# A change to a kernel

A Trainium2 kernel in Tile. Each change is traced through the code before it is run; then its result is given, and at the end why.

## The inputs

From the reference program:

~~~python
D_MODEL = 1024
BATCH = 1
SEQ = 1024
DEPTH = 1
HEAD_DIM = 64
RWKV_WIDTH = D_MODEL // 2
RWKV_HEADS = RWKV_WIDTH // HEAD_DIM
DECAY_LORA = 64
ICLR_LORA = 64
RWKV_GN_EPS = 64e-5
NSA_WIDTH = D_MODEL // 4
NSA_HEADS = NSA_WIDTH // HEAD_DIM
N_BRANCH = 3
CMP_BLOCK = 32
CMP_STRIDE = 16
SEL_BLOCK = 64
SEL_TOPK = 16
WINDOW = 512
MEM_LEN = 256
MEM_WIDTH = D_MODEL // 4
MEM_HEADS = 4
MEM_HEAD_DIM = MEM_WIDTH // MEM_HEADS
MIX_WIDTH = RWKV_WIDTH + NSA_WIDTH + MEM_WIDTH
ROPE_THETA = 500000.0
ROPE_DIM = HEAD_DIM // 4
Q_BLOCK = 128
NORM_EPS = 1e-6
NEG_INF = -1e30
FORCE_SCORE = 1e4
RWKV_SIZES = (RWKV_WIDTH, RWKV_WIDTH, RWKV_WIDTH, RWKV_WIDTH, DECAY_LORA, ICLR_LORA)
NSA_SIZES = (NSA_WIDTH, NSA_WIDTH, NSA_HEADS * N_BRANCH) + (HEAD_DIM,) * 6
MEM_SIZES = (MEM_WIDTH, MEM_WIDTH)
RWKV_COLS = sum(RWKV_SIZES)
NSA_COLS = sum(NSA_SIZES)
MEM_COLS = sum(MEM_SIZES)
IN_COLS = RWKV_COLS + NSA_COLS + MEM_COLS
RET_WIDTH = D_MODEL // 2
RET_HEADS = 4
CONV_GROUPS = 8
def setup_inputs(seed=0):
    out = dict(first_inputs(seed))
    for name, value in second_inputs(seed + 1).items():
        if name != "x":
            out[name + "_2"] = value
    return out
def setup_inputs(seed=0):
    import zlib
    import numpy as np
    out = dict(_drawn_inputs(seed))
    spreads = {}
    factors = {'rwkv_w_up': 8.0,
     'rwkv_ln_b': 4.623,
     'nsa_gate_b': 3.035,
     'ret_gn_w_2': 4.198,
     'norm2_w_2': 2.793,
     'router_g_b_2': 5.733,
     'router_e_b_2': 7.725,
     'final_norm_w_2': 2.856}
    for name, (base, spread) in spreads.items():
        noise = np.random.default_rng([zlib.crc32(name.encode()), seed]).standard_normal(out[name].shape)
        drawn = base * np.exp(spread * noise) if base else spread * noise
        out[name] = jnp.asarray(drawn.astype(out[name].dtype))
    for name, factor in factors.items():
        out[name] = (out[name] * factor).astype(out[name].dtype)
    return out
~~~

## The kernel

This version passes the check below. Parts that the changes do not touch are left out, as marked.

~~~python
import math
from contextlib import ExitStack
import numpy as np
import concourse.bass as bass
import concourse.tile as tile
from concourse import mybir
F32 = mybir.dt.float32
F32R = mybir.dt.float32r
BF = mybir.dt.bfloat16
I32 = mybir.dt.int32
U32 = mybir.dt.uint32
AF = mybir.ActivationFunctionType
OP = mybir.AluOpType
AX = mybir.AxisListType
PSUM = bass.MemoryType.PSUM
T, D, P = 1024, 1024, 128
NT = T // P
KD = D // P
EPS = 1e-6
GN_EPS = 64e-5
NEG = -1e30
CS = 64
NCH = T // CS
HS = 4
NE = 64
CAP = 64
NOV = 32
NCOL = P
NOSLOT = 4096
DR = D + 16
GAMMA = [1.0 - 2.0 ** (-5.0 - h) for h in range(HS)]
def _rope(theta, half, n):
    inv = np.float32(theta) ** (-np.arange(half, dtype=np.float32) / np.float32(half))
    ang = np.arange(n, dtype=np.float32)[:, None] * inv.astype(np.float32)[None, :]
    return np.cos(ang).astype(np.float32), np.sin(ang).astype(np.float32)
# ... lines 36 to 73 left out
_GROUPS = (("causal", "edge", "before", "ones"), ("ncos", "nsin", "tcos", "tsin", "tcaus", "gam"),
           ("iota", "slotv"))
_C = _constants()
_late = [k for g in _GROUPS for k in g]
_C = {**{k: v for k, v in _C.items() if k not in _late}, **{k: _C[k] for k in _late}}
_COFF = {}
# ... lines 80 to 83 left out
_GOFF = [_COFF[g[0]][0] for g in _GROUPS] + [_n]
CST = np.ascontiguousarray(np.concatenate(list(_C.values()), 1).astype(np.float32))
def body(tc, a, out, stop=None, dbg=None):
# ... lines 87 to 90 left out
    def pool(name, bufs, space=None, stack=None, **kw):
        if space is not None:
            kw["space"] = space
        if space is not bass.MemoryType.DRAM:
            kw["reuse_waits"] = "tile"
        return (stack or top).enter_context(tc.tile_pool(name=name, bufs=bufs, **kw))
    const = pool("const", 1)
    dram = pool("dram", 1, bass.MemoryType.DRAM)
    cur = {}
    def banks(stack, name, **tags):
        cur["pool"], cur["tags"] = pool(name, 1, PSUM, stack), tags
    def ps_tile(tag, name):
        n, b = cur["tags"][tag]
        return cur["pool"].tile([P, 512 * n], F32, tag=tag, bufs=b, name=name)
    def PS2(name):
        return ps_tile("p2", name)
    def P1(name):
        return ps_tile("p1", name)
    def Q1(name):
        return ps_tile("q1", name)
# ... lines 111 to 116 left out
    at = pool("at", 1, stack=s2, side="right")
    x0 = rw.tile([P, 3, D], F32, tag="E", name="x0")
    x0 = [x0[:, i] for i in range(3)] + [rw.tile([P, D], F32, tag="GT", name="x3")]
    cst = const.tile([P, _GOFF[0]], F32, name="cst")
# ... lines 121 to 123 left out
    def K(name):
        o, n = _COFF[name]
        return cst[:, o:o + n]
    def late(name):
        o, n = _COFF[name]
        return a["cst"][:, o:o + n]
    ident = K("ident")
    i64 = K("i64")
    maskb = const.tile([P, _GOFF[1] - _GOFF[0]], BF, name="maskb")
    causb, edgeb, beforeb, onesb = [maskb[:, x * P:(x + 1) * P] for x in range(4)]
    mhalf = const.tile([P, 64], F32, name="mhalf")
    nc.vector.memset(mhalf, -0.5)
    warm = const.tile([P, 1], F32, name="warm")
    nc.scalar.activation(warm, mhalf[:, 0:1], AF.Tanh)
    vec = const.tile([P, 224], F32, name="vec")
    nvec = [0]
    def vcol(n):
        nvec[0] += n
        return vec[:, nvec[0] - n:nvec[0]]
    def cols(src, n, eng=None):
        t = vcol(n)
        (eng or nc.gpsimd).dma_start(t, bass.AP(tensor=src.tensor, offset=src.offset, ap=[[1, P], [P, n]]),
                                     allow_slow_non_contiguous=True)
        return t
    def rsqrt(out_, in_, mul, add, tmp=None):
        n = 1
        for d in in_.shape[1:]:
            n *= d
        nc.vector.tensor_scalar(out_, in_, mul, add, op0=OP.mult, op1=OP.add)
        e = mhalf[0:in_.shape[0], :n]
        if len(in_.shape) > 2:
            e = e.rearrange("p (a b) -> p a b", a=in_.shape[1])
        nc.gpsimd.tensor_tensor(out_, out_, e, op=OP.pow)
    H2 = T // 2
    TH = NT // 2
    lohi = (slice(0, 64), slice(64, 128))
    ring = {"J": ["pj"], "V": ["v"]}
    turn = {"J": 0, "V": 0}
    def ring_tile(kind, name):
        turn[kind] += 1
        return ps_tile(ring[kind][turn[kind] % len(ring[kind])], name)
    def J1(name):
        return ring_tile("J", name)
    def V1(name):
        return ring_tile("V", name)
    def R1(name):
        return ps_tile("r", name)
    def S1(name):
        return ps_tile("s", name)
    def O1(name):
        return ps_tile("o", name)
    def load_w(src, parts, k0=0, kk=KD):
# ... lines 176 to 178 left out
        for h in range(2):
            hi, lo = [wp.tile([P, KD * P // 2], F32R, tag="w" + m, name="w" + m, bufs=4)[:, :g * n]
                      .rearrange("p (k n) -> p k n", k=g) for m in ("hi", "lo")]
            raw = wp.tile([P, KD * P // 2], F32, tag="wraw", name="wraw", bufs=4)[:, :g * n].rearrange("p (k n) -> p k n", k=g)
# ... lines 183 to 191 left out
    def row_rs(wk, xt, **kw):
        ss = wk.tile([P, 1], F32, tag="nss", name="nss", bufs=2)
        junk = wk.tile([P, D], BF, **{**dict(tag="junk", name="junk", bufs=1), **kw})
        nc.scalar.activation(junk, xt, AF.Square, accum_out=ss)
        rs = wk.tile([P, 1], F32, tag="nrs", name="nrs", bufs=2)
        rsqrt(rs, ss, 1.0 / D, EPS)
        return rs
    def row_gain(wk, name, src, bufs=1):
        t = wk.tile([P, D], F32, name=name, bufs=bufs)
        nc.sync.dma_start(t, bass.AP(tensor=src.tensor, offset=src.offset, ap=[[0, P], [1, D]]))
        return t
    def to_T(rows, hi, lo, gcol, t0=0):
        n = len(rows) * P
        t = slice(t0, t0 + n)
        for k in range(KD):
            pt = J1("ptr")
            for i, r in enumerate(rows):
                nc.tensor.transpose(pt[:, i * P:(i + 1) * P], r[:, k * P:(k + 1) * P], ident)
            nc.scalar.activation(hi[:, k, t], pt[:, 0:n], AF.Copy, scale=gcol[:, k:k + 1])
            nc.vector.scalar_tensor_tensor(lo[:, k, t], pt[:, 0:n], gcol[:, k:k + 1], hi[:, k, t].bitcast(F32),
                                           op0=OP.mult, op1=OP.subtract)
    first = []
    def proj(src, parts, hT=None):
        hT = hT or hTs
        n = sum(w for _, w in parts)
        ps = J1("pcm")
        for k, (wh, wl) in enumerate(first.pop() if first else load_w(src, parts)):
            for j, (w, h) in enumerate(((wh, hT[0]), (wh, hT[1]), (wl, hT[0]))):
                nc.tensor.matmul(ps[0:n], w, h[:, k], start=(k == 0 and j == 0), stop=(k == KD - 1 and j == 2))
        return ps[0:n]
# ... lines 222 to 227 left out
    def h_tiles(n=H2):
        return [hp.tile([P, KD, n], F32R, tag=f"h{m}", name=f"hT{m}") for m in "hl"]
    gcin = cols(a["norm_in_g"], KD, nc.scalar)
    memk = res.tile([P, 4, 256], F32R, name="memk")
    memv = res.tile([P, 2, 256], F32, name="memv")
    def norm_row(xt):
        nc.vector.tensor_scalar(xt, xt, row_rs(wk1, xt, tag="put", bufs=3), None, op0=OP.mult)
    def norm_in(src, n, gcol, hi, lo):
        for i in range(0, n, 2):
            rows = []
            for j in range(i, i + 2):
                xt = wk1.tile([P, D], F32, tag="xr", name="xr", bufs=2)
                nc.sync.dma_start(xt, src[j * P:(j + 1) * P, :])
                norm_row(xt)
                rows.append(xt)
            to_T(rows, hi, lo, gcol, i * P)
            yield 4
# ... lines 245 to 253 left out
    identb = const.tile([P, P], BF, name="identb")
    nc.vector.tensor_copy(identb, ident)
    mu = cols(a["rwkv_mu"], 17, nc.sync)
    omu = const.tile([P, 17], F32, name="omu")
# ... lines 258 to 266 left out
    hka = const.tile([P, 4], F32, name="hka")
    oka = const.tile([P, 4], F32, name="oka")
    PCa = const.tile([P, 4, NCH], F32, name="PCa")
    edge = const.tile([P, 17], F32, name="edge")
    d_AR = dram.tile([NCH, P, 4, 2, CS], F32, name="d_AR")
    d_BK = dram.tile([NT, P, 4, 2, P], F32, name="d_BK")
    d_VA = dram.tile([NCH, 2, CS, 2, 4, CS], F32, name="d_VA")
    d_gb = dram.tile([NT, P, 2, 4, P], F32, name="d_gb")
    d_y = dram.tile([KD, P, T], F32, name="d_y")
    ch = lambda z: z.rearrange("p (c t) -> p c t", t=CS)
    by_tile = lambda z: z.rearrange("p (n t) -> p n t", t=P)
    def tmp1(name, n=H2, bufs=1, tag=None):
        return wk1.tile([P, n], F32, tag=tag or name, name=name, bufs=bufs)
    def put():
        return tmp1("put", bufs=3)
    def mixed(H, c0, j, t):
        ps = proj(w_in, [(c0, P)])
        m = mu[:, j:j + 1]
        nc.scalar.activation(t, ps, AF.Copy, scale=omu[:, j:j + 1])
        nc.vector.scalar_tensor_tensor(t[:, 1:], ps[:, 0:H2 - 1], m, t[:, 1:], op0=OP.mult, op1=OP.add)
        if H:
            nc.vector.scalar_tensor_tensor(t[:, 0:1], edge[:, j:j + 1], m, t[:, 0:1], op0=OP.mult, op1=OP.add)
        else:
            nc.vector.tensor_copy(edge[:, j:j + 1], ps[:, H2 - 1:H2])
        return t
    def by_token(H, p, x, src):
        pt = V1("pvt")
        for i in range(TH):
            nc.tensor.transpose(pt[:, i * P:(i + 1) * P], src[:, i * P:(i + 1) * P], ident)
        s = put()
        nc.scalar.activation(s, pt, AF.Copy)
        for c in range(2):
            for h in range(2):
                nc.sync.dma_start(d_VA[8 * H + c:8 * H + 8:2, h, :, x, p].rearrange("n t v -> t n v"),
                                  s[lohi[c]].rearrange("t (n h v) -> t n h v", n=TH, h=2)[:, :, h])
    def derive(H, p, lora, tw, rest):
        ts = slice(TH * H, TH * H + TH)
        pc_ = slice(p * P, (p + 1) * P)
        tiles = [slice(i * P, (i + 1) * P) for i in range(TH)]
        up = wk1.tile([P, 2, P], F32, tag="up", name="lup", bufs=2)
# ... lines 307 to 318 left out
        nc.scalar.activation(th1, pz, AF.Tanh, scale=0.5)
# ... lines 320 to 322 left out
        Pw = wk1.tile([P, 16 + H2], F32, tag="Pw", name="Pw")[:, 0:8 * (CS + 1)].rearrange("p (c t) -> p c t", c=8)
# ... lines 324 to 329 left out
        nc.scalar.activation(Pi, pL, AF.Exp, scale=-1.0)
        nc.vector.tensor_copy(PCa[:, p, 8 * H:8 * H + 8], Pw[:, :, CS])
        kn = tmp1("kn")
        nc.scalar.activation(kn, k, AF.Square, scale=k_k[:, p:p + 1])
# ... lines 334 to 339 left out
        ri = wk1.tile([P, 8], F32, tag="ri", name="ri")
# ... lines 341 to 375 left out
        nc.scalar.activation(th, g, AF.Tanh, scale=0.5)
# ... lines 377 to 379 left out
        def bonus():
            pbn = V1("pbn")
            nc.tensor.matmul(pbn, K("hsum"), r, start=True, stop=True)
            o = put()
            nc.vector.tensor_tensor(o, pbn, v, op=OP.mult)
            nc.sync.dma_start(d_gb[ts, :, 1, p].rearrange("n q t -> q n t"), by_tile(o))
        rest.append(bonus)
    def rwkv_proj(H):
        lora = mixed(H, 2048, 16, tmp1("lora"))
        tw = wk1.tile([65, H2], F32, tag="tw", name="tw")
        nc.vector.memset(tw[64:65], 1.0)
        nc.scalar.activation(tw[0:64], lora[0:64], AF.Tanh)
        yield 5
        rest = []
        for p in range(4):
            yield from derive(H, p, lora, tw, rest)
        rest.pop()()
    N0 = 2176
    M0 = N0 + 908
    ksT = res.tile([P, T], F32R, name="ksT")
    kwT = res.tile([P, T], F32R, name="kwT")
    vsw = res.tile([P, NT, 2, P], F32R, name="vsw")
    gl = res.tile([P, NT, 12], F32, name="gl")
    kcl = res.tile([P, 16], F32, name="kcl")
    cact = res.tile([P, 64], F32, name="cact")
    kcT, vcm = [[res.tile([P, P], F32, name=f"{n}{H}") for H in range(2)] for n in ("kcT", "vcm")]
# ... lines 406 to 411 left out
    nc.gpsimd.dma_start(gbc, bass.AP(tensor=a["nsa_gate_b"].tensor, offset=a["nsa_gate_b"].offset, ap=[[1, 12], [1, 1]]))
# ... lines 413 to 415 left out
    d_q = dram.tile([NT, P, 4, P], F32, name="d_q")
    d_qn = dram.tile([NT, P, 2, P], F32, name="d_qn")
    d_mq = dram.tile([NT, P, 4, P], F32, name="d_mq")
    d_gate = dram.tile([NT, P, 4, P], F32, name="d_gate")
    def compress(H):
        c0, n = (0, 31) if H == 0 else (31, 32)
        cw1 = []
        def fetch():
            g = len(cw1)
            cw1.append(tmp1("cw1", tag=("k", "r", "v", "th")[g]).rearrange("p (j o) -> p j o", j=8))
            for b, m in enumerate(("nsa_cmp_k_w1", "nsa_cmp_v_w1")):
                nc.sync.dma_start(cw1[g][lohi[b]], a[m][0].rearrange("(j d) o -> d j o", d=64)[:, 8 * g:8 * g + 8])
# ... lines 428 to 430 left out
        kcv = wk1.tile([P, 16 + H2], F32, tag="Pw", name="kcv")
        if H:
            nc.vector.tensor_copy(kcv[:, 0:16], kcl)
        ps = proj(w_in, [(N0 + 524, P)]).rearrange("p (c j) -> p c j", j=16)
# ... lines 435 to 441 left out
        cth, cin = [wk1.tile([P, 32], F32, tag=m, name=m) for m in ("cth", "cin")]
# ... lines 443 to 459 left out
        cw2 = wk1.tile([P, 2, 64], F32, tag="cw2", name="cw2")
# ... lines 461 to 476 left out
    def att_proj(H):
# ... lines 478 to 482 left out
        rope = wk1.tile([P, 2, H2], F32, tag="xr", name="rope", bufs=2)
        for x, n in enumerate(("ncos", "nsin")):
            nc.sync.dma_start(rope[:, x], late(n)[:, cs])
        def turned(src, eng):
            xs, xc = put(), tmp1("xc", tag="kn")
            eng.tensor_tensor(xs, src, rope[:, 1], op=OP.mult)
            eng.tensor_tensor(xc, src, rope[:, 0], op=OP.mult)
            yield 6
            pd = V1("pd")
            nc.tensor.matmul(pd, K("rot"), xs, start=True, stop=True)
            nc.vector.tensor_tensor(xc, pd, xc, op=OP.add)
            return xc
# ... lines 495 to 513 left out
        ps = proj(w_in, [(N0 + 512, 12)])
# ... lines 515 to 575 left out
    d_n = dram.tile([2, 4, 8, 4, 32, 32], F32, name="d_n")
    d_t = dram.tile([2, 2, 4, 8, 4, 32, 32], F32, name="d_t")
    AR = rw.tile([P, 2, 4, 3, CS], F32, name="AR")
    TT = rw.tile([P, 2, 4, CS], F32, name="TT")
# ... lines 580 to 582 left out
    def rtile(tag, shape, bufs=1, name=None):
        return rw.tile([P] + shape, F32, tag=tag, name=name or tag, bufs=bufs)
# ... lines 585 to 622 left out
    def rwkv_tile(i):
        H, c0 = i // TH, 2 * (i % TH)
        PC = [(p, c) for c in range(2) for p in range(4)]
# ... lines 626 to 628 left out
        BK = rtile("BK", [4, 2, P])
        nc.sync.dma_start(BK, d_BK[i])
        UV = rtile("UV", [2, 4, 2, CS])
# ... lines 632 to 645 left out
        E = rtile("E", [4, 2, 3, 2, CS])
# ... lines 647 to 686 left out
        GT = rtile("GT", [8, P])
        for g in range(2):
# ... lines 689 to 694 left out
            W = rtile("W", [4, 64])
# ... lines 696 to 708 left out
        Y = rtile("Y", [4, 2, CS])
# ... lines 710 to 738 left out
        Y = Y.rearrange("q p c t -> q (p c t)")
# ... lines 740 to 771 left out
    def finish_heads(i, o, x):
        sqh = at.tile([P, 4, 64], F32, tag="sqh", name="sqh")
        nc.vector.tensor_tensor(sqh, o, o, op=OP.mult)
        st = at.tile([P, 4], F32, tag="st", name="st", bufs=2)
        nc.vector.tensor_reduce(st, sqh, axis=AX.X, op=OP.add)
        rsqrt(st, st, 4.0 / 64, 4 * EPS)
        sg = at.tile([P, 2, P], F32, tag="sg", name="sg", bufs=2)
# ... lines 779 to 789 left out
    def queries(src):
        qd = at.tile([P, 4 * P], F32, tag="acc", name="qd", bufs=4)
        nc.sync.dma_start(qd, src.rearrange("q h t -> q (h t)"))
        qh = at.tile([P, 4 * P], F32R, tag="qh", name="qh")
        nc.scalar.activation(qh, qd, AF.Copy)
        ql = at.tile([P, 4 * P], F32R, tag="ql", name="ql")
        nc.vector.tensor_sub(ql, qd, qh.bitcast(F32))
        return qh, ql
    def mem_tile(i):
        qh, ql = queries(d_mq[i])
        nm = at.tile([P, 4], F32, tag="nm", name="nm", bufs=2)
        dn = at.tile([P, 4], F32, tag="dn", name="dn", bufs=2)
        prs = []
        for j in range(2):
# ... lines 804 to 811 left out
            pr = at.tile([P, 2, 256], F32, tag="acc", name="prm", bufs=4)
# ... lines 813 to 819 left out
        for e in range(2):
# ... lines 821 to 824 left out
            pT = at.tile([P, 4, P], F32R, tag="pl", name="pTm", bufs=2).bitcast(F32)
# ... lines 826 to 834 left out
        o = at.tile([P, 4, 64], F32, tag="o", name="om", bufs=2)
# ... lines 836 to 839 left out
    def nsa_tile(i):
        H = i // TH
        qn = at.tile([P, 2, P], F32, tag="qn", name="qn")
        nc.sync.dma_start(qn, d_qn[i])
        qh, ql = queries(d_q[i])
        den = at.tile([P, 4, 3], F32, tag="den", name="den", bufs=2)
        b0 = max(0, i - 4)
        sc = at.tile([P, 4, 64], F32, tag="sc", name="sc")
        w0 = 56 - 8 * i
        ps = S1("pc")
# ... lines 850 to 853 left out
        mc = at.tile([P, 4], F32, tag="mc", name="mc")
        nc.vector.tensor_reduce(mc, sc, axis=AX.X, op=OP.max)
# ... lines 856 to 863 left out
        pcT = at.tile([P, 2, P], F32, tag="sqh", name="pcT")
        nc.scalar.activation(pcT, pt[:, 0:256].rearrange("p (c t) -> p c t", c=2), AF.Copy)
        yield 0.5
        o = at.tile([P, 4, 64], F32, tag="o", name="on", bufs=2)
# ... lines 868 to 870 left out
        def weight(br, d):
            nc.vector.tensor_scalar(den[:, :, br], d, 1e-30, None, op0=OP.max)
            nc.vector.reciprocal(den[:, :, br], den[:, :, br])
            nc.vector.tensor_tensor(den[:, :, br], den[:, :, br], gl[:, i].rearrange("p (h b) -> p h b", b=3)[:, :, br],
                                    op=OP.mult)
            return den[:, :, br:br + 1].to_broadcast([P, 4, 64])
        nc.vector.tensor_tensor(o, poc[:, 0:256].rearrange("p (h n) -> p h n", h=4), weight(0, den[:, :, 0]), op=OP.mult)
        yield 0.5
        mx = at.tile([P, 2, 2, 4], F32, tag="mx", name="mx")
        sm = at.tile([P, 2, 2, 4], F32, tag="sm", name="sm")
        for br, kT in enumerate((ksT, kwT)):
# ... lines 882 to 885 left out
            for n, (u, v) in enumerate(zip(cut, cut[1:])):
# ... lines 887 to 891 left out
                def with_v():
                    j, bs, parts = ready.pop(0)
                    for k, b in enumerate(bs):
                        for p_ in parts:
                            nc.tensor.matmul(po[:, 256 * j:256 * j + 256], vsw[:, s0 + u + b, br], p_[:, 256 * k:256 * k + 256],
                                             start=(b == 0 and p_ is parts[0]), stop=(b == v - u - 1 and p_ is parts[1]))
                    return 0.302 * len(bs)
                for j in range(2):
                    prs = []
                    for h in (2 * j, 2 * j + 1):
# ... lines 902 to 911 left out
                        pr = at.tile([P, 4 * P], F32, tag="acc", name="pr", bufs=4)
# ... lines 913 to 917 left out
                    for g in range(0, v - u, 2):
# ... lines 919 to 925 left out
                        ph, pl = [at.tile([P, 4 * P], F32R, tag=t, name=t, bufs=2) for t in ("ph", "pl")]
# ... lines 927 to 935 left out
                oS = at.tile([P, 4 * P], F32R, tag="pl", name="oS", bufs=2).bitcast(F32)
# ... lines 937 to 942 left out
                t = at.tile([P, 4, 64], F32, tag=("sc", "sqh")[n], name="ob")
# ... lines 944 to 949 left out
            else:
                m, mb = at.tile([P, 4], F32, tag="mc", name="m"), mx[:, br]
# ... lines 952 to 964 left out
    def recur(H):
        if H == 0:
            yield from inverse(0)
        for i in range(TH * H, TH * H + TH):
            yield from rwkv_tile(i)
        yield from ends.pop()
        if H == 0:
            yield from inverse(1)
    def attend(H):
        for i in range(TH * H, TH * H + TH):
            yield from mem_tile(i)
            yield from nsa_tile(i)
    d_x1 = dram.tile([NT, P, D], F32, name="d_x1")
    d_y2 = dram.tile([KD, P, T], F32, name="d_y2")
    d_x2 = dram.tile([T, DR], F32, name="d_x2")
    w_in2 = a["w_in_2"][0]
    keep = const
    Sst = keep.tile([P, HS, P], F32, name="Sst")
    hist = keep.tile([P, 4, 2], F32, name="hist")
    rcon = keep.tile([P, _GOFF[3] - _GOFF[2]], F32, name="rcon")
    nc.gpsimd.dma_start(rcon, a["cst"][:, _GOFF[2]:_GOFF[3]])
    rc = {k: rcon[:, _COFF[k][0] - _GOFF[2]:_COFF[k][0] - _GOFF[2] + _COFF[k][1]] for k in _GROUPS[2]}
    ex = keep.tile([P, NT, 2], F32, name="ex")
    rank = keep.tile([P, NT, 2], F32, name="rank")
    cnt = [keep.tile([P, NE], F32, name=f"cnt{H}") for H in range(2)]
    idx0 = keep.tile([P, NE // 2], F32, name="idx0")
    idx2 = keep.tile([P, NE // 2], I32, name="idx2")
    idxt = keep.tile([P, NE // 2], I32, name="idxt")
    ovr2 = keep.tile([CAP, NOV], I32, name="ovr2")
    ovrt = keep.tile([CAP, NOV], I32, name="ovrt")
    eov = keep.tile([1, NOV + 1], I32, name="eov")
# ... lines 996 to 998 left out
    cw = vcol(12).rearrange("p (j c) -> p j c", j=3)
    nc.gpsimd.dma_start(cw, bass.AP(tensor=a["conv_w_2"].tensor, offset=a["conv_w_2"].offset,
                                    ap=[[1, P], [512, 3], [P, 4]]), allow_slow_non_contiguous=True)
    gc2 = cols(a["norm2_w_2"], KD)
    g28 = vcol(KD)
    nc.gpsimd.dma_start(g28, a["norm2_w_2"].rearrange("o (p k) -> p (o k)", k=KD))
    rbr = vcol(72)
    for o, n, w in ((0, "router_g_b_2", 8), (8, "router_e_b_2", 64)):
        nc.gpsimd.dma_start(rbr[:, o:o + w], bass.AP(tensor=a[n].tensor, offset=a[n].offset, ap=[[0, P], [1, w]]))
    def out_proj(wk, H, wsrc, ysrc, rsrc, order, then=None):
        cs = slice(H2 * H, H2 * H + H2)
        rows = [wk.tile([P, D], F32, tag="rr", name="rr", bufs=4) for _ in range(TH)]
        def parts(g):
            ys = []
            for k in range(2):
                yh, yl = [wk.tile([P, H2], F32R, tag=f"y{m}", name=f"y{m}", bufs=4) for m in "hl"]
                yr = wp.tile([P, H2], F32, tag="wraw", name="yr", bufs=4)
                nc.sync.dma_start(yr, ysrc[2 * g + k, :, cs])
                nc.scalar.activation(yh, yr, AF.Copy)
                nc.vector.tensor_sub(yl, yr, yh.bitcast(F32))
                ys.append((yh, yl))
            return ys
# ... lines 1021 to 1046 left out
    def close_first(H, wk, wg=None):
        gf = row_gain(wg or wk, "g", a["norm_final_g"])
        rows = yield from out_proj(wk, H, a["w_out"][0], d_y, lambda i: a["x"][0, i * P:(i + 1) * P, :], (2, 3, 0, 1))
        for i, rr in enumerate(rows):
            n = TH * H + i
            jk = dict(tag="yl", bufs=4)
            nc.vector.scalar_tensor_tensor(rr, rr, row_rs(wk, rr, **jk), gf, op0=OP.mult, op1=OP.mult)
            nc.sync.dma_start(d_x1[n], rr)
            if "x1" in dbg:
                nc.sync.dma_start(dbg["x1"][n * P:(n + 1) * P], rr)
            nc.scalar.activation(rr, rr, AF.Copy, scale=row_rs(wk, rr, **jk))
        return rows
    proj_ = proj
    def turn_rows(rows):
        h2 = h_tiles()
        to_T(rows, *h2, gc1)
        return h2
    def second_mixer(H, h2):
        proj = lambda src, parts: proj_(src, parts, h2)
        ts, cs = slice(TH * H, TH * H + TH), slice(H2 * H, H2 * H + H2)
        with ExitStack() as st:
            wk = pool("wkE", 1, stack=st)
            def tmp(name, bufs=1, tag=None):
                return wk.tile([P, H2], F32, tag=tag or name, name=name, bufs=bufs)
            rope = wk.tile([P, 2, H2], F32, name="rope2")
# ... lines 1072 to 1074 left out
            tcaus = wk.tile([P, P], F32, name="tcaus")
            nc.sync.dma_start(tcaus, late("tcaus"))
            def turned(h, x, gam):
                ps = proj(w_in2, [(512 * x + h * P, P)])
                xs, xc = tmp("xs", 2), tmp(f"qk{x}", 2)
                nc.vector.tensor_tensor(xc, ps, rope[:, 0], op=OP.mult)
                for o, r in zip(lohi, lohi[::-1]):
                    nc.vector.tensor_tensor(xs[o], ps[r], rope[r, 1], op=OP.mult)
                nc.gpsimd.tensor_tensor(xc, xs, xc, op=OP.add)
                nc.gpsimd.tensor_tensor(by_tile(xc), by_tile(xc), gam[:, x, None, :].to_broadcast([P, TH, P]),
                                        op=OP.mult)
                return xc
            def by_token(src, name):
                pt = V1("pbt")
                for n in range(TH):
                    nc.tensor.transpose(pt[:, n * P:(n + 1) * P], src[:, n * P:(n + 1) * P], ident)
                t = tmp(name, 2)
                nc.scalar.activation(t, pt, AF.Copy)
                return t
            def retention(h):
                gam = wk.tile([P, 2, P], F32, tag="gam", name="gam", bufs=2)
# ... lines 1096 to 1111 left out
            def drive(g):
                behind = rest.pop() if rest else iter(())
                for c in g:
                    yield c
                    yield next(behind, 0)
                for c in behind:
                    yield c
            def retain(h, qT, kT, kt, vt, sg):
# ... lines 1120 to 1150 left out
                bs = wk.tile([P, TH, 6], F32, tag="bs", name="bs", bufs=2)
                mv = wk.tile([P, TH, 2], F32, tag="mv", name="mv", bufs=2)
# ... lines 1153 to 1155 left out
                rs = wk.tile([P, TH], F32, tag="rs", name="rs", bufs=2)
# ... lines 1157 to 1168 left out
            def conv(c):
                u, acc = tmp("cu", 2, "xs"), tmp("ca", 2, "kt")
                cu = wk.tile([P, H2 + 2], F32, tag="cc", name="cc")
# ... lines 1172 to 1191 left out
    def router(wk, H):
        ts = slice(TH * H, TH * H + TH)
        n8, n2, n1, m64 = [P, TH, 8], [P, TH, 2], [P, TH], [P, 2, 2, NE]
        def tmp(shape, name, dt=F32):
            return wkR.tile(shape, dt, name=name)
# ... lines 1197 to 1200 left out
        work = wkR.tile([P, D], F32, tag="g", name="work")
        Mall = work[:, 0:512].rearrange("p (t c e) -> p t c e", t=TH, c=2)
        O = work[:, 512:768].rearrange("p (t c e) -> p t c e", t=2, c=2)
        rk = work[:, 768:1024].rearrange("p (t c e) -> p t c e", t=2, c=2)
        sel, earlier = tmp([P, 2, 8, 8], "sel"), tmp([P, 2, NE], "earlier")
        Vall = tmp([P, TH, 2, NE], "Vall")
        pi = O1("pidx")
        gl8 = L[:, :, 0:8]
        def tile_(i, rr, c):
# ... lines 1210 to 1212 left out
            tT = wk.tile([P, 4, P], F32, tag="tT", name="tT", bufs=2)
            for k in range(4):
                nc.scalar.activation(tT[:, k], pt[:, k * P:(k + 1) * P], AF.Copy, scale=gc2[:, 4 * c + k:4 * c + k + 1])
            if c:
                junk = wk.tile([P, D], BF, tag="junk", name="junk")
# ... lines 1218 to 1247 left out
            M, V = Mall[:, q], Vall[:, q]
# ... lines 1249 to 1281 left out
        def last():
# ... lines 1283 to 1302 left out
            G = tmp(n2, "G")
# ... lines 1304 to 1312 left out
    def overflow():
        if True:
            scr, rings, used = mk.tile([P, D], F32, tag="xT", name="scr"), {}, [0]
# ... lines 1316 to 1389 left out
    def close_second(H, behind=None):
        wk = wkX
        if H == 0:
            rwt[0] = wkR.tile([P, KD, 72], F32, name="rwt")
# ... lines 1394 to 1398 left out
        tile_, last = router(wk, H)
        flow = []
        def step():
            for g in list(flow):
                if next(g, 1):
                    flow.remove(g)
        def then(*tile):
            step()
            if tile:
                i, rr, c = tile
                if c:
                    nc.sync.dma_start(d_x2[(TH * H + i) * P:(TH * H + i + 1) * P, 0:D], rr)
                flow.append(tile_(*tile))
            return 0.5
# ... lines 1413 to 1419 left out
    def weave(*streams, until=()):
        live = [[t0, n, g, rate] for n, (g, t0, rate) in enumerate(streams)]
        wait = set(until) or set(range(len(streams)))
        while wait:
            s = min(live, key=lambda z: z[:2])
            c = next(s[2], None)
            if c is None:
                live.remove(s)
                wait.discard(s[1])
            else:
                s[0] += c * s[3]
    def first_stage(H):
        if H:
            hTs[:] = h_tiles()
            yield from norm_in(a["x"][0, H2 * H:H2 * H + H2], TH, gcin, *hTs)
        yield from rwkv_proj(H)
    def chain(*gens):
        for g in gens:
            yield from g
    def narrow(g, J, V):
        ring.update(J=J, V=V)
        yield from g
    def third_stage(H):
        with ExitStack() as st:
            rows = yield from close_first(H, pool("wkD", 1, stack=st))
            h2 = turn_rows(rows)
        yield 6
        yield from second_mixer(H, h2)
# ... lines 1448 to 1454 left out
    weave((g0, 0, 1), (recur(1), 0.2, 1.9), (attend(1), 0.1, 0.8), until=(1, 2))
# ... lines 1456 to 1459 left out
    pm = ExitStack()
    wA = pool("wA", 1, stack=pm, side="right")
    wkR = pool("wkR", 1, stack=pm, side="right")
    sF = ExitStack()
# ... lines 1464 to 1466 left out
    def keep_rows():
        got.append((yield from close_first(1, wkX, wkR)))
# ... lines 1469 to 1471 left out
    SLOTS = ["A"] * 3 + ["hh", "hl"] + ["B"] * 2 + ["C"] * 2 + (["A"] * 3 + ["B"] * 2 + ["C"] * 2) * (3 * NE // 7)
    FIRST = [(0, 0), (0, 1), (2, 0), (1, 0), (1, 1), (2, 1), (3, 0), (3, 1), (1, 2)]
    wB = {}
    npc = [0]
    def piece(slot):
        pl, tag, n = {"A": (wA, "mw", 3), "B": (wB.get("B"), "mw", 2), "C": (wB.get("C"), "mw", 2)}.get(slot, (hp, slot, 1))
        return pl.tile([P, 4096], F32, tag=tag, name="mw", bufs=n)
    def load_piece(e, j, after=None, t=None):
        src = a[("w_gate_2", "w_up_2", "w_down_2")[j]][0][e]
        if t is None:
            t = piece(SLOTS[npc[0]])
            npc[0] += 1
            if npc[0] <= 3:
                after = idx0
        if after is not None:
            nc.gpsimd.tensor_copy(t[:, 0:1], after[:, 0:1])
        nc.sync.dma_start(t, src.rearrange("(p k) n -> p (k n)", p=P))
        return t
    early = {FIRST[n]: load_piece(*FIRST[n]) for n in range(3)}
    def load_early():
        for n in FIRST[3:5]:
            early[n] = load_piece(*n)
            yield 1
    def load_more(rr):
        sw.close()
        for m in "CB":
            wB[m] = pool("w" + m, 1, stack=pm)
        for n in FIRST[5:8]:
            early[n] = load_piece(*n, after=rr[:, D - 1:] if n == FIRST[7] else None)
    weave((close_second(1, load_more), 0, 1), (load_early(), 15, 15))
    early[FIRST[8]] = load_piece(*FIRST[8], after=rsw[0])
# ... lines 1503 to 1506 left out
    mk = pool("mk", 1, stack=pm)
    xgs = [mk.tile([P, DR], F32, name=f"xg{j}") for j in range(2)]
    for t in xgs:
        nc.scalar.activation(t, mhalf[:, 0:1].to_broadcast([P, DR]), AF.Copy, scale=0.0)
    def turn_slots(xg, n, g=0):
        xT = (wkR if g % 2 else mk).tile([P, KD, n], F32, tag="g" if g % 2 else "xT", name="xT")
        yield xT
        for q in range(2):
            px = P1("pxT")
            for k in range(4):
                nc.tensor.transpose(px[:, k * n:(k + 1) * n], xg[0:n, 4 * q + k:D:KD], ident[0:n, 0:n])
            sl = slice(4 * q, 4 * q + 4)
            nc.vector.tensor_tensor(xT[:, sl], px[:, 0:4 * n].rearrange("p (k t) -> p k t", k=4),
                                    g28[:, sl, None].to_broadcast([P, 4, n]), op=OP.mult)
            yield
    def scales(xg, n, second):
        rq, gt = mk.tile([CAP, 2, 2], F32, tag="rq", name="rq", bufs=2), mk.tile([P, 2], F32, tag="gt", name="gt", bufs=2)
        for h in range(n // CAP):
            r = lohi[h]
            nc.vector.tensor_scalar(rq[:, 0, h:h + 1], xg[r, D:D + 1], 0.5, None, op0=OP.mult)
            nc.vector.scalar_tensor_tensor(rq[:, 1, h:h + 1], xg[r, D:D + 1], 0.5, xg[r, D:D + 1],
                                           op0=OP.mult, op1=OP.mult)
            for o in lohi:
                nc.vector.scalar_tensor_tensor(gt[o, h:h + 1], xg[r, D + 2:D + 3], second[r], xg[r, D + 1:D + 2],
                                               op0=OP.mult, op1=OP.add)
        return rq, gt
    def ffn_in(xT, rq, pieces, h, up):
        ph_ = Q1("pgu")
        for k in range(KD):
            for s in range(2):
                nc.tensor.matmul(ph_[lohi[s]], xT[:, k], pieces[s][:, k * 512:(k + 1) * 512],
                                 start=(k == 0), stop=(k == KD - 1))
        th = wkR.tile([CAP, 512], F32, tag=("rwt", "Vall")[h], name="mth")
        nc.scalar.activation(th, ph_[0:64], AF.Tanh, scale=rq[:, 0, h:h + 1])
        nc.vector.scalar_tensor_tensor(th, th, 1.0, ph_[0:64], op0=OP.add, op1=OP.mult)
        nc.vector.scalar_tensor_tensor(up[lohi[h]], th, rq[:, 1, h:h + 1], ph_[64:128], op0=OP.mult, op1=OP.mult)
    def up_tile():
        return mk.tile([P, 512], F32, tag="up", name="up")
    yos = []
    def turn_up(up, n=P, tag=None):
        phT = P1("phT")
        for k in range(4):
            nc.tensor.transpose(phT[:, k * n:(k + 1) * n], up[0:n, k:512:4], ident[0:n, 0:n])
        hT = (wkR if tag else mk).tile([P, 4, n], F32, tag=tag or "hT", name="hT")
        nc.scalar.copy(hT, phT[:, 0:4 * n].rearrange("p (k t) -> p k t", k=4))
        return hT
    def ffn_out(hT, piece, gt, b, h, last=False):
        py = [PS2("pyd")] * 2
        if last:
            py = [ps_tile("s2", "pyd")[:, 0:512] for _ in range(2)]
        for k in range(4):
            for s in range(2):
                nc.tensor.matmul(py[s][lohi[s]], hT[:, k, lohi[h]], piece[:, k * 1024 + s * 512:k * 1024 + s * 512 + 512],
                                 start=(k == 0), stop=(k == 3))
        if not yos:
            yo = mk.tile([P, 2, 2, D], F32R, tag="ten", name="yo")
            yos.extend(yo[:, j] for j in range(2))
        y = yos[b][lohi[h]]
        for s, o in enumerate(lohi):
            nc.scalar.activation(y[:, 0, 512 * s:512 * s + 512], py[s][o], AF.Copy, scale=gt[o, h:h + 1])
        def low():
            for s, o in enumerate(lohi):
                nc.vector.scalar_tensor_tensor(y[:, 1, 512 * s:512 * s + 512], py[s][o], gt[o, h:h + 1],
                                               y[:, 0, 512 * s:512 * s + 512].bitcast(F32), op0=OP.mult, op1=OP.subtract)
        return low
    def onehot(w, sh, n=P):
        for i in range(w.shape[1]):
            nc.gpsimd.tensor_scalar(w[0:n, i], iota[0:n], sh[0:n, i:i + 1], None, op0=OP.is_equal)
        return w
    def spread_one(ps, w, yo, n=P, start=True):
        for s in range(2):
            cs = slice(512 * s, 512 * s + 512)
            for x in range(2):
                nc.tensor.matmul(ps[:, cs], w[0:n], yo[0:n, x, cs], start=(start and x == 0), stop=(x == 1))
    def spread(sh, yo, q, n=P):
        w = onehot(mk.tile([P, TH, P], F32R, tag="wt", name="wt", bufs=2), sh[:, TH * q:TH * q + TH], n)
        for i in range(TH):
            ps, x2 = ps_tile("s2", "psp"), x2s[TH * q + i]
            spread_one(ps, w[:, i], yo, n)
            nc.vector.tensor_tensor(x2, ps, x2, op=OP.add)
            yield
    def gather(xg, gidx):
        nc.gpsimd.indirect_dma_start(
            out=xg, out_offset=None, in_=d_x2[:, :],
            in_offset=bass.IndirectOffsetOnAxis(ap=gidx, axis=0), bounds_check=T - 1, oob_is_err=False)
    def tokens(idx, n, name, m):
        f = mk.tile([P, m], F32, name=name)
        nc.vector.tensor_copy(f[0:n], idx)
        sh = mk.tile([P, m, NT], F32, name=name + "s")
        nc.vector.tensor_tensor(sh[0:n], f[0:n, :, None].to_broadcast([n, m, NT]),
                                first[0:n, None, :].to_broadcast([n, m, NT]), op=OP.subtract)
        return f, sh
    def choice(o, f, idx):
        nc.vector.scalar_tensor_tensor(o, f, -2.0, idx, op0=OP.mult, op1=OP.add)
    NPAIR = NE // 2
    first = mk.tile([P, NT], F32, name="first")
    nc.vector.tensor_scalar(first, iota[:, 0:NT], float(P), None, op0=OP.mult)
    tf, tsh = tokens(idxt, P, "tf", NPAIR)
    second = mk.tile([P, NPAIR], F32, name="second")
    choice(second, tf, idx2)
    over = overflow()
    x2s = []
    def all_of(turn):
        xT = next(turn)
        for _ in turn:
            pass
        return xT
    def weights(e, js):
        return [early.pop((e, j)) if (e, j) in early else load_piece(e, j) for j in js]
    ready = {}
    def turned(g):
        turn = turn_slots(xgs[g % 2], P, g)
        xTs[g] = next(turn)
        return turn
    def enter(g):
        sc = scales(xgs[g % 2], P, second[:, g:g + 1])
        if g + 2 < NPAIR:
            gather(xgs[g % 2], idxt[:, g + 2:g + 3])
        up = up_tile()
        ffn_in(xTs[g][:, :, lohi[0]], sc[0], weights(2 * g, range(2)), 0, up)
        ready[g] = sc, up
    xTs = {}
    held = []
    def third():
        if not held:
            return lambda: None
        hT, e, gt, b = held.pop()
        return ffn_out(hT, weights(e, [2])[0], gt, b, 1)
    def rows_of(g, q):
        todo = spread(tsh[:, g], yos[g % 2], q) if g >= 0 else iter(())
        def some(n):
            for _ in range(n):
                next(todo, None)
        return some
    def pair(g):
        (rq, gt), up = ready.pop(g)
        ffn_in(xTs.pop(g)[:, :, lohi[1]], rq, weights(2 * g + 1, range(2)), 1, up)
        low = third()
        hT = turn_up(up)
        some = rows_of(g - 2, 1)
        some(2)
        turn = turned(g + 2) if 0 < g < NPAIR - 2 else iter(())
        next(turn, None)
        some(2)
        low()
        enter(g + 1)
        if g == 0:
            for x in ("hh", "hl"):
                t = piece(x).rearrange("p (n d) -> p n d", n=4)
                for i in range(4):
                    n = len(x2s)
                    nc.sync.dma_start(t[:, i], d_x2[n * P:(n + 1) * P, 0:D])
                    x2s.append(t[:, i])
            for _ in over:
                pass
            turn = turned(2)
        low = ffn_out(hT, weights(2 * g, [2])[0], gt, g % 2, 0)
        some = rows_of(g - 1, 0)
        some(2)
        next(turn, None)
        some(2)
        low()
        for _ in turn:
            pass
        held.append((hT, 2 * g + 1, gt, g % 2))
    def last_pair(g):
        (rq, gt), up = ready.pop(g)
        src = a["final_norm_w_2"]
        nc.sync.dma_start(gfin, bass.AP(tensor=src.tensor, offset=src.offset, ap=[[0, P], [1, D]]))
        ffn_in(xTs.pop(g)[:, :, lohi[1]], rq, weights(2 * g + 1, range(2)), 1, up)
        low = third()
        downs = [weights(2 * g + h, [2])[0] for h in range(2)]
        some = rows_of(g - 2, 1)
        some(2)
        low()
        hT = turn_up(up)
        some(2)
        for q in range(2):
            rows_of(g - 1, q)(4)
        return [(hT, downs[h], gt, g % 2, h, h == 1) for h in range(2)]
    with tc.manual_schedule(engines={mybir.EngineType.Pool}):
        for g in range(2):
            gather(xgs[g], idxt[:, g:g + 1])
        early[0, 2] = load_piece(0, 2, xgs[0], mk.tile([P, 4096], F32, tag="ten", name="ten"))
        idle = ps_tile("s2", "idle")
        for n in range(7):
            nc.tensor.matmul(idle[:, 0:NPAIR * NT], ident, tsh.rearrange("p g t -> p (g t)"), start=True, stop=True)
        for _ in turned(0):
            pass
        enter(0)
        for _ in turned(1):
            pass
        for g in range(2):
            pair(g)
    gfin = xgs[1 - NPAIR % 2][:, 0:D]
    with tc.manual_schedule(engines={mybir.EngineType.PE, mybir.EngineType.DVE, mybir.EngineType.Pool}):
        for g in range(2, NPAIR - 1):
            pair(g)
        lastout = last_pair(NPAIR - 1)
        n_ov = nc.values_load(eov[0:1, NOV:NOV + 1], min_val=0, max_val=NOV)
        with tc.For_i(0, n_ov, 1) as j:
            ev = nc.values_load(eov[0:1, bass.ds(j, 1)], min_val=0, max_val=NE - 1)
            ic = mk.tile([CAP, 2], I32, tag="ic", name="ic")
            nc.vector.tensor_copy(ic[:, 0:1], ovrt[:, bass.ds(j, 1)])
            nc.vector.tensor_copy(ic[:, 1:2], ovr2[:, bass.ds(j, 1)])
            gather(xgs[NPAIR % 2][0:CAP], ic[:, 0:1])
            f, sh = tokens(ic[:, 0:1], CAP, "of", 1)
            c2 = mk.tile([P, 1], F32, name="c2")
            choice(c2[0:CAP], f[0:CAP], ic[:, 1:2])
            xT, (rq, gt) = all_of(turn_slots(xgs[NPAIR % 2], CAP)), scales(xgs[NPAIR % 2], CAP, c2)
            pieces = []
            for w in ("w_gate_2", "w_up_2", "w_down_2"):
                pieces.append(piece("A"))
                nc.sync.dma_start(pieces[-1], a[w][0][bass.ds(ev, 1)].rearrange("o (p k) n -> p (o k n)", p=P))
            b = NPAIR % 2
            up = up_tile()
            ffn_in(xT, rq, pieces, 0, up)
            ffn_out(turn_up(up, CAP, "Vall"), pieces[2], gt, b, 0)()
            for q in range(2):
                for _ in spread(sh[:, 0], yos[b], q, CAP):
                    pass
        yo = yos[1 - NPAIR % 2]
        def final(i, x2):
            ps = ps_tile("s2", "psp")
            by_pe = i % 2 == 0
            if by_pe:
                for s in range(2):
                    nc.tensor.matmul(ps[:, 512 * s:512 * s + 512], ident, x2[:, 512 * s:512 * s + 512], start=True, stop=False)
            yield
            spread_one(ps, hot[:, i], yo, start=not by_pe)
            if not by_pe:
                nc.vector.tensor_tensor(x2, ps, x2, op=OP.add)
                ps = x2
            ss, rs = [mk.tile([P, 1], F32, tag=m, name=m, bufs=4) for m in ("nss", "nrs")]
            junk = mk.tile([P, D], BF, tag="wt", name="junk", bufs=2)
            nc.scalar.activation(junk, ps, AF.Square, accum_out=ss)
            nc.gpsimd.tensor_scalar(rs, ss, 1.0 / D, EPS, op0=OP.mult, op1=OP.add)
            nc.gpsimd.tensor_tensor(rs, rs, mhalf[:, 0:1], op=OP.pow)
            yield
            nc.vector.scalar_tensor_tensor(x2, ps, rs, gfin, op0=OP.mult, op1=OP.mult)
            nc.sync.dma_start(out[0, i * P:(i + 1) * P, :], x2)
            yield
        hot = onehot(wkR.tile([P, NT, P], F32R, tag="g", name="wt"), tsh[:, NPAIR - 1])
        for z in lastout:
            ffn_out(*z)()
        pe.close()
        banks(pm, "psF", s2=(2, 4))
        fin = [final(i, x2) for i, x2 in enumerate(x2s)]
        for st in (0, 0, 1, 1, 2, 0, 2, 3, 1, 3, 4, 2, 4, 5, 3, 5, 6, 4, 6, 7, 5, 7, 6, 7):
            next(fin[st])
    pm.close()
    s3.close()
    top.close()
_INS = ['x', 'mem', 'norm_in_g', 'w_in', 'rwkv_mu', 'rwkv_w0', 'rwkv_w_up', 'rwkv_a0', 'rwkv_a_up', 'rwkv_k_k',
        'rwkv_k_a', 'rwkv_r_k', 'rwkv_ln_w', 'rwkv_ln_b', 'nsa_cmp_pos', 'nsa_cmp_k_w1', 'nsa_cmp_k_w2',
        'nsa_cmp_v_w1', 'nsa_cmp_v_w2', 'nsa_gate_b', 'nsa_out_g', 'mem_norm_g', 'w_mem_kv', 'mem_out_g', 'w_out',
        'norm_final_g', 'norm1_w_2', 'w_in_2', 'ret_gn_w_2', 'conv_w_2', 'w_o_2', 'norm2_w_2', 'router_g_w_2',
        'router_g_b_2', 'router_e_w_2', 'router_e_b_2', 'w_gate_2', 'w_up_2', 'w_down_2', 'final_norm_w_2']
def kernel(**inputs):
    import concourse.bacc as bacc
    from concourse.bass_utils import run_bass_kernel_spmd
    nc = bacc.Bacc("TRN2", target_bir_lowering=False, num_devices=1)
    arrays, args = {}, {}
    for name in _INS + ["cst"]:
        arr = CST if name == "cst" else np.ascontiguousarray(inputs[name])
        arrays[f"in_{name}_dram"] = arr
        args[name] = nc.dram_tensor(f"in_{name}_dram", arr.shape, mybir.dt.from_np(arr.dtype),
                                    kind="ExternalInput").ap()
    out = nc.dram_tensor("out_0_dram", (1, T, D), F32, kind="ExternalOutput").ap()
# ... lines 1776 to 1780 left out
~~~

## The check

Each version is built for the chip and then run in the instruction-level simulator with its race detector on. The run must end, and the outputs must be finite and agree with the reference within bounds. A version can fail by a data race, a semaphore race, a deadlock, NaN or inf, wrong values, a read of memory that it has not written, or a refusal by the build. The simulator fills memory that was never written with NaN and refuses most reads of bytes that still belong to an earlier tile. Tile gives a tile its slot at its first write; tiles of one tag take their slots in the order in which the code first writes them, while other ready work may be reordered; a deadlock over slots is found when the kernel is built. The race detector takes semaphore waits and drains, with what follows from them, as order. Queue order serves between TensorE's matmuls and transposes, except in the row-tile case below; on another engine it does not order a compute instruction's write after an earlier compute instruction's read, whatever the distance. It also counts as data races, when nothing orders them, two engines on one PSUM bank and 32-partition quadrant, reads included; two matmuls from different row tiles of one tiling mode into one bank and quadrant; and two Pool instructions in which different Q7 cores both read or both write the same 16 partitions, the cores being counted from each operand's start partition. A wait on an engine's compute instruction covers its earlier compute instructions. Most reads of SBUF or PSUM bytes last written under another tensor's name are refused, padding included.

## Change 1, to the kernel above

~~~diff
--- before.py
+++ after.py
@@ -976,6 +976,7 @@
             yield from nsa_tile(i)
     d_x1 = dram.tile([NT, P, D], F32, name="d_x1")
     d_y2 = dram.tile([KD, P, T], F32, name="d_y2")
+    d_yc = dram.tile([2 * T, D], F32, name="d_yc")
     d_x2 = dram.tile([T, DR], F32, name="d_x2")
     w_in2 = a["w_in_2"][0]
     keep = const
@@ -1460,6 +1461,9 @@
     pm = ExitStack()
     wA = pool("wA", 1, stack=pm, side="right")
     wkR = pool("wkR", 1, stack=pm, side="right")
+    zero = wA.tile([P, 4096], F32, tag="mw", name="zero", bufs=3)[:, 0:D]
+    nc.gpsimd.memset(zero, 0.0)
+    nc.gpsimd.dma_start(d_yc.rearrange("(n p) d -> p n d", p=P), zero[:, None, :].to_broadcast([P, 2 * NT, D]))
     sF = ExitStack()
     wkX = pool("wkX", 1, stack=sF, side="right")
     rwt, rsw = [None], [None]
@@ -1550,7 +1554,8 @@
         hT = (wkR if tag else mk).tile([P, 4, n], F32, tag=tag or "hT", name="hT")
         nc.scalar.copy(hT, phT[:, 0:4 * n].rearrange("p (k t) -> p k t", k=4))
         return hT
-    def ffn_out(hT, piece, gt, b, h, last=False):
+    SENT = (2, 7, 12, 16, 20, 24)
+    def ffn_out(hT, piece, gt, b, h, last=False, whole=False):
         py = [PS2("pyd")] * 2
         if last:
             py = [ps_tile("s2", "pyd")[:, 0:512] for _ in range(2)]
@@ -1562,6 +1567,10 @@
             yo = mk.tile([P, 2, 2, D], F32R, tag="ten", name="yo")
             yos.extend(yo[:, j] for j in range(2))
         y = yos[b][lohi[h]]
+        if whole:
+            for s, o in enumerate(lohi):
+                nc.scalar.activation(y[:, 0, 512 * s:512 * s + 512].bitcast(F32), py[s][o], AF.Copy, scale=gt[o, h:h + 1])
+            return lambda: None
         for s, o in enumerate(lohi):
             nc.scalar.activation(y[:, 0, 512 * s:512 * s + 512], py[s][o], AF.Copy, scale=gt[o, h:h + 1])
         def low():
@@ -1631,13 +1640,26 @@
         if not held:
             return lambda: None
         hT, e, gt, b = held.pop()
-        return ffn_out(hT, weights(e, [2])[0], gt, b, 1)
+        return ffn_out(hT, weights(e, [2])[0], gt, b, 1, whole=e // 2 in SENT)
     def rows_of(g, q):
-        todo = spread(tsh[:, g], yos[g % 2], q) if g >= 0 else iter(())
+        todo = spread(tsh[:, g], yos[g % 2], q) if g >= 0 and g not in SENT else iter(())
+        if g in SENT and q == 0:
+            nc.gpsimd.indirect_dma_start(
+                out=d_yc[:, :], out_offset=bass.IndirectOffsetOnAxis(ap=idx2[:, g:g + 1], axis=0),
+                in_=yos[g % 2][:, 0].bitcast(F32), in_offset=None, bounds_check=2 * T - 1, oob_is_err=False)
         def some(n):
             for _ in range(n):
                 next(todo, None)
         return some
+    def take_back(j):
+        t = piece(SLOTS[npc[0]]).rearrange("p (n x) -> p n x", n=2)
+        npc[0] += 1
+        nc.sync.dma_start(t, d_yc[512 * j:512 * j + 512].rearrange("(n p c) d -> p n (c d)", n=2, c=2))
+        for n in range(2):
+            x2 = x2s[2 * j + n]
+            for c in range(2):
+                nc.vector.tensor_tensor(x2, t[:, n, c * D:(c + 1) * D], x2, op=OP.add)
+            yield
     def pair(g):
         (rq, gt), up = ready.pop(g)
         ffn_in(xTs.pop(g)[:, :, lohi[1]], rq, weights(2 * g + 1, range(2)), 1, up)
@@ -1660,11 +1682,14 @@
             for _ in over:
                 pass
             turn = turned(2)
-        low = ffn_out(hT, weights(2 * g, [2])[0], gt, g % 2, 0)
+        low = ffn_out(hT, weights(2 * g, [2])[0], gt, g % 2, 0, whole=g in SENT)
         some = rows_of(g - 1, 0)
+        back = take_back(g - (NPAIR - 5)) if g >= NPAIR - 5 else iter(())
         some(2)
+        next(back, None)
         next(turn, None)
         some(2)
+        next(back, None)
         low()
         for _ in turn:
             pass
~~~

### Trace

1. Hunks in order.
 - `d_yc`: new DRAM tile [2048, 1024] F32.
 - After `wkR`: `zero`, a `wA` tile of tag "mw" (3 slots), cut to `[:, 0:D]`; a Pool memset and a Pool-queue DMA fill `d_yc`.
 - `SENT`, and `whole` in `ffn_out`: ACT writes `y[:, 0]` as F32, and `low` does nothing.
 - `third` and `rows_of`: for g in SENT no spread, but one indirect scatter by `idx2[:, g]`.
 - `take_back(j)`: one weight slot (`npc` +1), a DMA of 512 rows, four DVE adds into `x2s`.
 - `pair`: passes `whole`, and steps `back` from g = 27.

2. Zero fill. `d_yc.rearrange("(n p) d -> p n d", p=P)` has n = 16, and the source is `[P, 2 * NT, D]` = [128, 16, 1024]. The shapes agree. The source repeats by step 0, which the Trainium skill's DMA page allows for a source, and every destination element is named once. Runs are 4 KiB, 2048 in all, 128 per engine. Only the memset bytes are read. All 2048 rows are written under the name `d_yc` before any scatter in code order, and Tile tracks that write-after-write.

3. Slot of `zero`. It has the shape and tag of an A piece, so there is no space growth. Does it starve the three early A pieces? The third needs `zero` released, which needs only its DMA. That DMA waits on the memset alone. Closed.

4. What is in `idx2`? `choice` forms `-2*f + idx2` with f from `idxt`, and `scales` uses the result as the second-choice factor, so idx2 = 2·token + c. The lines computing it are left out, but this printed use fixes it. An empty slot's token must lie at or above 1024 for `gather` to skip it and for `spread` to hit no row, so its idx2 is at least 2048. `bounds_check=2 * T - 1` with `oob_is_err=False` drops it. `NOSLOT = 4096` fits: 4096 > 2047 and 2048 > 1023.

5. Duplicates in one scatter lose data by the skill's DMA page. One (token, choice) pair goes to one expert and one slot, so no valid row repeats within a column or across columns. Scatter never has to accumulate.

6. Source completeness. At pair(3), `third()` pops the held h=1 of g = 2 and writes `yos[0][64:128]`. Half h=0 was written in pair(2). Only later does `rows_of(2, 0)` scatter `yos[0][:, 0]`, all 128 partitions. The next write of `yos[0]` is pair(4)'s `ffn_out` h=0, a tracked write-after-read. The call `rows_of(g-2, 1)` in pair(4) yields nothing and issues nothing, so there is exactly one scatter per sent g. The last is g = 24, in pair(25). `last_pair` asks for 29 and 30, not in SENT.

7. Parities and `whole`. `third` uses `e // 2`: e = 5 gives 2. `pair` uses g. Both halves of a sent pair are full F32, and the low half is not needed because only `[:, 0]` leaves. The stale `y[:, 1]` is read by no matmul, as the spread is skipped; the next unsent pair of that parity rewrites both parts. Gate scaling is unchanged.

8. F32 writes into an F32R tile through `.bitcast(F32)`. Could the build object that matmuls read unrounded F32R data? Every matmul reading `yo` in `spread_one` follows F32R writes of the same bytes by an unsent pair. A check that looks at the last writer is content; one over the whole tensor is not visible in the text. It stays a residual risk.

9. Read back. `pair` runs for g = 27..30, giving j = 0..3. Rows 512j..512j+511 under `"(n p c) d -> p n (c d)"`: row = 512j + 256n + 2p + c, token = 256j + 128n + p, which is partition p of `x2s[2j+n]`. Correct for all eight tiles. The tile is viewed as [128, 2, 2048], equal to the source. Both c halves are added. First `next(back)` does the DMA and n = 0, the second does n = 1. The generator is left at its last yield with all adds issued. Unsent rows supply zero. The last scatter precedes pair(27), and Tile orders the read after it through `d_yc`.

10. Overflow entries are beyond the slots, so they are not in `idx2`; they reach `x2s` through the loop's spread. No loss or double count.

11. `npc` length. SLOTS holds 9 + 7·27 = 198. Weights use 192 − 1 (piece (0, 2) brings its own tile) = 191, plus 4 is 195. No index error.

12. The shift by 4 moves the tail. Before: the last downs were indices 189 and 190; (180, 181) mod 7 = 5, 6, both C. Now they are 193 and 194; (184, 185) mod 7 = 2, 3, so down(62) is in A and down(63) in B. `lastout` reads them only after `For_i`, whose body takes three `piece("A")` from the three A slots. Is that a deadlock?

13. Following it. Two A slots, of up(63) and down(61), have all readers before the loop and are released. The loop's gate and up pieces take them. The down piece needs a third, held by down(62) until after the loop. Slots come from a free pool rather than a fixed rotation, so it may take the slot of gate or up once `ffn_in` has read it. `ffn_in(xT, rq, pieces, 0, up)` reads only `pieces[0]` and `pieces[1]`; `pieces[2]` is first read in `ffn_out`. Its DMA is on the sync engine, outside the manual engines, and nothing `ffn_in` needs follows it on that queue. The wait resolves inside the iteration, slower but acyclic. With strict slot rotation it would hang; that remains the tightest point.

14. Slots for `take_back` itself. When it is written, the tag's earlier tiles have all their readers earlier in code order, and its source is complete since pair(25). No cycle. In pairs 27..30 the DVE adds wait on this DMA.

15. Legality of new operands. Pool touches only SBUF and DRAM. ACT reads PSUM and writes SBUF. DVE adds have both inputs at partition 0. The indirect DMA is on the Pool queue, with a [128, 1] I32 offset as in `gather`. No PSUM tile is added; with `whole` the DVE reads of `pyd` go, so its release waits on PE and ACT only.

16. Weighing. Arithmetic, indices, coverage of `d_yc` and ordering all close. The riskiest new effect is the moved slot of down(62) across the overflow loop, closed by `ffn_in` needing only two pieces before the third gets a slot; next comes the F32 view of `yo`, closed by the F32R rewrites before each spread. The forecast is a pass, with a build deadlock as the main alternative.

Verdict before the run: it passes the check (chance of passing: 66 in 100).

### Result

The version deadlocked.

~~~text
DeadlockException: Deadlock detected!
Tile mw_20089 (needed by I-20032, BassTileLoopBlock from kernel.py::1732) is waiting for a slot of tag 'mw' (without tag= or offset=, a tile's tag is its name) of pool 'wA' (bufs=3); only 1 of that tag's slots is held (by mw_19918), but this control-flow block can't start until as many are free as its body uses.
If the tiles on a line above must be live at the same time, raise bufs= for their tag or give some of them another tag.
  line 1801, in kernel: with tile.TileContext(nc) as tc:
~~~

## Trying a fix

Step 12 places the last down pieces correctly, but step 13 wrongly lets the loop start with one A slot held. The message says that the loop block, `I-20032`, needs as many free slots as its body uses. The body calls `piece("A")` three times and `wA` has `bufs=3`, yet `mw_19918` holds one; by the arithmetic that is down(62). Its index was 189, and (189 - 9) mod 7 = 5 gave C. The four `npc[0] += 1` in `take_back` make it 193, and 184 mod 7 = 2 gives A. `lastout` reads it only after `For_i`. A repair must keep tiles that outlive the loop out of A. Dropping the increment restores every weight's tag; skipping three further entries would also do, but would leave no spare entry in `SLOTS`.

~~~diff
--- before.py
+++ after.py
@@ -1654,5 +1654,4 @@
     def take_back(j):
         t = piece(SLOTS[npc[0]]).rearrange("p (n x) -> p n x", n=2)
-        npc[0] += 1
         nc.sync.dma_start(t, d_yc[512 * j:512 * j + 512].rearrange("(n p c) d -> p n (c d)", n=2, c=2))
         for n in range(2):
~~~

Down(62) and down(63) return to indices 189 and 190, both C, so all three A slots can be released before the loop. Each `take_back` tile shares its tag with the next weight, but earlier tiles of that tag have their readers before it in code, and its own adds end within the pair. No space is added. The remaining risk is a fault the build hid, in the scatter's values or the F32 view of `yo`. Chance of passing: 82 in 100.

The patched version was refused by the build.

~~~text
DOES NOT COMPILE: [INTERNAL_ERROR] [NCC_INLA001] Unhandled exception with message: === BIR verification failed ===
Reason: Instruction output is consumed by FP32r matmult I-15206 but is not rounded to FP32r
Instruction: I-15373
Opcode: Activation
Instruction Source: (Activation: I-15373)Source Kernel "kernel:"File "kernel.py",line 1572
Output index: 0
Argument AP:
Access Pattern: [[4096,64],[1,512]]
Offset: 0
Memory Location: {yo_15083}@SB<0,136096>(128x16384)#Internal DebugInfo: <yo_15083||[128, 2, 2, 1024]>
[cut]
~~~

### A second try, on top of the first

The slot fault is gone; the refusal is another fault, which it hid. Activation `I-15373`, line 1572, is the `whole` write through `.bitcast(F32)` into `yo_15083`: 64 partitions, 512 elements, offset 0. FP32r matmul `I-15206` reads that tensor in `spread_one`. Step 8 relied on unsent pairs rewriting the bytes with rounded values, yet the build still counts the unrounded write as consumed; the rest of the message is cut. A write as F32R would pass but lose the low part, so the full values need a tensor no FP32r matmul reads. A piece of A supplies it without new space: beside it two slots remain, enough for gate and up together; B would leave one. It lives from the first half's write to the scatter.

~~~diff
--- before.py
+++ after.py
@@ -1556,4 +1556,7 @@
         return hT
     SENT = (2, 7, 12, 16, 20, 24)
+    sent = []
+    def sent_tile():
+        return piece("A")[:, 0:D]
     def ffn_out(hT, piece, gt, b, h, last=False, whole=False):
         py = [PS2("pyd")] * 2
@@ -1569,6 +1572,8 @@
         y = yos[b][lohi[h]]
         if whole:
+            if h == 0:
+                sent.append(sent_tile())
             for s, o in enumerate(lohi):
-                nc.scalar.activation(y[:, 0, 512 * s:512 * s + 512].bitcast(F32), py[s][o], AF.Copy, scale=gt[o, h:h + 1])
+                nc.scalar.activation(sent[0][lohi[h], 512 * s:512 * s + 512], py[s][o], AF.Copy, scale=gt[o, h:h + 1])
             return lambda: None
         for s, o in enumerate(lohi):
@@ -1647,5 +1652,5 @@
             nc.gpsimd.indirect_dma_start(
                 out=d_yc[:, :], out_offset=bass.IndirectOffsetOnAxis(ap=idx2[:, g:g + 1], axis=0),
-                in_=yos[g % 2][:, 0].bitcast(F32), in_offset=None, bounds_check=2 * T - 1, oob_is_err=False)
+                in_=sent.pop(), in_offset=None, bounds_check=2 * T - 1, oob_is_err=False)
         def some(n):
             for _ in range(n):
~~~

No unrounded write reaches `yo` any more, and the pieces feed only F32 matmuls. `sent_tile` stands outside `ffn_out`, whose argument `piece` hides the function of that name. Both halves fill all 128 partitions before the scatter, and the members of `SENT` are never adjacent, so one entry is held at a time. Gate, up and the following down fit the two remaining A slots. The last such tile goes in pair 25, before the loop. Values of `idx2` in left-out lines remain the main risk. Chance of passing: 80 in 100.

The patched version passed the check.

The run confirms both patches together: the build orders and verifies the program, and the values agree, though not on a chip. Both faults are cured and the whole change is kept; an A slot is held from each sent pair's first write to its scatter. "the full values need a tensor no FP32r matmul reads" is too strong: a rounded high part and its low part in `yo`, both scattered, could carry them. "A write as F32R would pass" was not run. "A repair must keep tiles that outlive the loop out of A" is too strong as well: the message also names more `bufs` for the tag, or another tag for some of the tiles.

## Why change 1 failed

For the first fault the message gives the rule: this control-flow block can't start until as many slots of tag 'mw' of pool `wA` are free as its body uses. Before the change only weight loads stepped `npc`, so both downs that outlive the loop sat in `wC`, while the loop's body drew on `wA`.

The second fault has a rule of the build: an Activation output that an FP32r matmul is found to consume must be rounded to FP32r by the instruction that writes it. A view by `.bitcast(F32)` makes that write unrounded, and later F32R writes of the same bytes did not satisfy the build. Before the change every ACT and DVE write into `yo` was made as F32R.

On a chip. The build stops while the instructions are being ordered, so no program exists and nothing reaches a chip.

The trace in hindsight. Step 12 found the right tiles, pool and loop, and its numbers hold. Step 13 closed it wrongly: "The wait resolves inside the iteration, slower but acyclic". It treated the loop's body as straight-line code, in which the third A tile could take a slot freed by gate or up. The printed code gave the sum at entry: three `pieces.append(piece("A"))` and one tile read after the loop, so 3 + 1 > 3. Whether allocation is a free pool or a rotation did not decide it. Step 16 repeated the closure, though it named a build deadlock as the main alternative.

Step 8 saw the second fault and called it "a residual risk", which was right, but step 16 then closed it by "the F32R rewrites before each spread". The run after the first patch refuted that.

To carry over. When a change draws an extra tile from a repeating slot sequence, recompute the pool of every later tile that stays live across a control-flow block. The block needs all the slots that its body's new tiles use free at entry, on top of any slot held by a tile that the body does not use and that is read after it. When a change writes unrounded values through a view into a tensor that FP32r matmuls read, do not count on later rounded writes to satisfy the build: use another tensor, or keep the parts rounded.
